# A change to a kernel

A Trainium2 kernel in raw Bass. Each change is traced through the code before it is run; then its result is given, and at the end why.

## The inputs

From the reference program:

~~~python
D_MODEL = 1024
BATCH = 1
SEQ = 1024
DEPTH = 1
D_POOL = D_MODEL
POOL_WINDOWS = (2, 4, 8, 16)
POOL_GROUPS = len(POOL_WINDOWS)
POOL_GROUP_WIDTH = D_POOL // POOL_GROUPS
D_SSM = D_MODEL
SSM_GROUP = 16
SSM_GROUPS = D_SSM // SSM_GROUP
SSM_STATE = 64
DT_MIN = 1e-3
DT_MAX = 1e-1
RMS_EPS = 1e-6
IN_SPLITS = (D_POOL, 2 * D_POOL, 2 * D_POOL + D_SSM, 2 * D_POOL + 2 * D_SSM,
             2 * D_POOL + 2 * D_SSM + D_MODEL)
IN_COLS = 2 * D_POOL + 2 * D_SSM + 2 * D_MODEL
kernel_name = 'hybrid_pool_s5_gated_block'
_drawn_inputs = setup_inputs
def setup_inputs(seed: int = 0) -> dict:
    key = jax.random.key(seed)
    ks = jax.random.split(key, 24)
    f32 = jnp.float32
    def nrm(k, shape, s):
        return jax.random.normal(k, shape, f32) * s
    G, P, H = SSM_GROUPS, SSM_STATE, SSM_GROUP
    n_idx = jnp.arange(P, dtype=f32)
    return {
        'x': nrm(ks[0], (BATCH, SEQ, D_MODEL), 1.0),
        'c': nrm(ks[1], (BATCH, D_MODEL), 1.0),
        'w_ada': nrm(ks[2], (DEPTH, D_MODEL, 3 * D_MODEL), 0.5 * D_MODEL ** -0.5),
        'b_ada': nrm(ks[3], (DEPTH, 3 * D_MODEL), 0.02),
        'norm_pre': 1.0 + nrm(ks[4], (DEPTH, D_MODEL), 0.02),
        'norm_post': 1.0 + nrm(ks[5], (DEPTH, D_MODEL), 0.02),
        'w_in': nrm(ks[6], (DEPTH, D_MODEL, IN_COLS), D_MODEL ** -0.5),
        'pool_w': nrm(ks[7], (DEPTH, POOL_GROUPS, POOL_GROUP_WIDTH, POOL_GROUP_WIDTH),
                      POOL_GROUP_WIDTH ** -0.5),
        'pool_scale': 1.0 + nrm(ks[8], (DEPTH, D_POOL), 0.02),
        'ssm_a_re': -0.5 + nrm(ks[9], (DEPTH, G, P), 0.01),
        'ssm_a_im': math.pi * n_idx + nrm(ks[10], (DEPTH, G, P), 0.01),
        'ssm_log_dt': jax.random.uniform(ks[11], (DEPTH, G), f32,
                                         math.log(DT_MIN), math.log(DT_MAX)),
        'ssm_b_re': nrm(ks[12], (DEPTH, G, P, H), (2 * H) ** -0.5),
        'ssm_b_im': nrm(ks[13], (DEPTH, G, P, H), (2 * H) ** -0.5),
        'ssm_c_re': nrm(ks[14], (DEPTH, G, H, P), P ** -0.5),
        'ssm_c_im': nrm(ks[15], (DEPTH, G, H, P), P ** -0.5),
        'ssm_d': nrm(ks[16], (DEPTH, G, H), 0.5),
        'glu_w': nrm(ks[17], (DEPTH, D_SSM, D_SSM), D_SSM ** -0.5),
        'glu_b': nrm(ks[18], (DEPTH, D_SSM), 0.02),
        'w_branch_pool': nrm(ks[19], (DEPTH, D_POOL, D_MODEL), D_POOL ** -0.5),
        'w_branch_ssm': nrm(ks[20], (DEPTH, D_SSM, D_MODEL), D_SSM ** -0.5),
        'w_out': nrm(ks[21], (DEPTH, D_MODEL, D_MODEL), D_MODEL ** -0.5),
    }
def setup_inputs(seed=0):
    import zlib
    import numpy as np
    out = dict(_drawn_inputs(seed))
    spreads = {}
    factors = {'norm_pre': 6.655,
     'norm_post': 22.46,
     'pool_scale': 25.821,
     'ssm_a_re': 64.0,
     'ssm_a_im': 43.256,
     'ssm_log_dt': 50.68,
     'ssm_b_re': 61.04,
     'ssm_b_im': 61.2,
     'ssm_c_re': 59.496,
     'ssm_c_im': 61.12,
     'glu_w': 6.216,
     'glu_b': 64.0}
    for name, (base, spread) in spreads.items():
        noise = np.random.default_rng([zlib.crc32(name.encode()), seed]).standard_normal(out[name].shape)
        drawn = base * np.exp(spread * noise) if base else spread * noise
        out[name] = __import__('jax').numpy.asarray(drawn.astype(out[name].dtype))
    for name, factor in factors.items():
        out[name] = (out[name] * factor).astype(out[name].dtype)
    return out
~~~

## The kernel

This version passes the check below. Parts that the changes do not touch are left out, as marked.

~~~python
from contextlib import ExitStack
import concourse.bass as bass
from concourse import mybir
from concourse.alu_op_type import AluOpType as ALU
ACT = mybir.ActivationFunctionType
F32 = mybir.dt.float32
F32R = mybir.dt.float32r
I32 = mybir.dt.int32
P = 128
D = 1024
KT = D // P
SEQ = 1024
CH = 8
NC = SEQ // CH
HALF = 512
G = 64
SG = 16
NS = 64
GB = P // SG
# ... lines 20 to 24 left out
TILE = 4096
# ... lines 26 to 89 left out
def half_pi_parts():
    unit = 10 ** 35
    rest, parts = 157079632679489661923132169163975144, []
    rest <<= 34
    for bits in (10, 22, 34):
        n = rest // (unit << (34 - bits))
        parts.append(n / 2 ** bits)
        rest -= n * (unit << (34 - bits))
    return parts + [rest / (unit << 34)]
class Steps:
    def __init__(self, eng, sem):
        self.eng, self.sem, self.k = eng, sem, 0
    def did(self, ins):
        ins.then_inc(self.sem, 1)
        self.k += 1
    def landed(self):
        self.eng.wait_ge(self.sem, self.k)
    def do(self, ins):
        self.did(ins)
        self.landed()
def build(nc, x, c_d, cols_d, consts_d, a_re_d, a_im_d, log_dt_d, bc_d, w_ada_d, wstream_d, pool_d, w_out_d, out):
    ctx = ExitStack()
    with ctx:
        def sem(name):
            return ctx.enter_context(nc.semaphore(name))
        def psum(name):
            return ctx.enter_context(nc.psum_tensor(name, [P, 2 * HALF], F32))
        cur = [-(-nc.sbuf_base // 64) * 64]
        def at(name, shape, offset, dt=F32):
            return nc.alloc_sbuf_tensor_at(name, shape, dt, offset=offset)
        def nbytes(shape):
            n = 4
            for s in shape[1:]:
                n *= s
            return -(-n // 32) * 32
        def new(name, shape, dt=F32):
            t = at(name, shape, cur[0], dt)
            cur[0] += nbytes(shape)
            return t
        big = [P, KT, SEQ]
        b_shape = [P, 4, 2, 4, HALF]
        bop_at = cur[0]
        bop = new("bop", b_shape, F32R)
        ada = at("ada", b_shape, bop_at)
        raw_at = cur[0]
        raw = [new(f"raw{s}", [P, KT, P]) for s in range(2)]
        w_hi_at = cur[0]
        w_hi = [new(f"w_hi{s}", [P, KT, P], F32R) for s in range(2)]
        w_lo_at = cur[0]
        w_lo = [new(f"w_lo{s}", [P, KT, P], F32R) for s in range(2)]
        squares = at("squares", [P, SEQ], raw_at + 3 * TILE)
        gt_at = cur[0]
        gt = [new(f"gt{s}", [P, SEQ]) for s in range(2)]
        mod_out = at("mod_out", [P, 2, D], gt_at)
        rt_at = cur[0]
# ... lines 145 to 152 stand in the diff
            return ap.rearrange("p (f m) -> p f m", f=2)
        h_full = [at(f"h_full{k}", [P, SEQ], a_at + (2 * (k % 4) + k // 4) * TILE) for k in range(KT)]
        t_hi = at("t_hi", [P, 4, 4, HALF], a_at, F32R)
        t_lo = at("t_lo", [P, 4, 4, HALF], b_at, F32R)
        t_f = at("t_f", [P, 4, 4, HALF], b_at)
        x_tok = at("x_tok", big, b_at)
        wx_hi = at("wx_hi", [P, KT, P], c_at + 5 * TILE, F32R)
        wx_lo = at("wx_lo", [P, KT, P], rt_at + TILE, F32R)
        coef = at("coef", [P, G, CF], c_at)
        pair_raw = [at("pair_raw0", [P, 2, KT, P], c_at), at("pair_raw1", [P, 2, KT, P], raw_at)]
        pair_first = at("pair_first", [P, 2, KT, P], rt_at)
        def pair_weights(j):
            return pair_raw[(j + 1) % 2] if j else pair_first
        r_shape = [P, 4, HALF]
        r_hi = [at("r_hi0", r_shape, c_at + 2 * TILE, F32R), at("r_hi1", r_shape, w_hi_at, F32R)]
        r_lo = [at("r_lo0", r_shape, c_at + 4 * TILE, F32R), at("r_lo1", r_shape, w_lo_at, F32R)]
        r_f = [at("r_f0", r_shape, c_at + 4 * TILE), at("r_f1", r_shape, w_lo_at)]
        y_hi = at("y_hi", big, a_at, F32R)
        y_lo = at("y_lo", big, c_at, F32R)
        y_raw = at("y_raw", big, b_at)
        m_hi, m_lo = y_hi, y_lo
        wo_raw = at("wo_raw", [P, KT, D], b_at)
        wo_lo = at("wo_lo", [P, KT, D], b_at, F32R)
        wo_hi_big = at("wo_hi", [P, KT, D], bop_at, F32R)
        wo_hi_first = [at(f"wo_hi{n}", [P, D], raw_at + o * TILE, F32R) for n, o in enumerate((2, 4, 1, 0))]
        wo_hi = [t[:, :] for t in wo_hi_first] + [wo_hi_big[:, n, :] for n in range(4, KT)]
        p1 = [0]
        def ssm(name, shape, dt=F32):
            t = at(name, shape, p1[0], dt)
            p1[0] += nbytes(shape)
            return t
        p1[0] = bop_at + 4 * TILE
        v = ssm("v", [P, GB, CH, SG])
        vt = ssm("vt", [P, GB, CH, SG])
        win_new = at("win_new", [P, GB, P], p1[0])
        cos_p = ssm("cos_p", [P, GB, NC])
        wout_new = at("wout_new", [P, GB, CH, SG], p1[0])
        sin_p = ssm("sin_p", [P, GB, NC])
        assert p1[0] <= bop_at + 8 * TILE
        p1[0] = c_at + 6 * TILE
        bc = ssm("bc", [P, 5, GB, SG])
        cf = ssm("cf", [P, GB, IO])
        assert p1[0] <= c_at + 7 * TILE
        p1[0] = c_at + 7 * TILE
        cfp = ssm("cfp", [P, GB, CF - IO])
        ks = ssm("ks", [P, GB, SG])
        dk = ssm("dk", [P, GB, SG])
        assert p1[0] <= c_at + 8 * TILE
        b12 = at("b12", [P, 4, HALF], bop_at + 6 * TILE)
        p1[0] = c_at
        win = ssm("win", [P, GB, P])
        u_in = [ssm("u_in0", [P, GB, NC])]
        pool_hi = ssm("pool_hi", [P, 2, SEQ], F32R)
        pool_lo = ssm("pool_lo", [P, 2, SEQ], F32R)
# ... lines 207 to 213 stand in the diff
        y_act = ssm("y_act", [P, GB, NC])
        cos_t, sin_t = [], []
        for s in range(2):
            cos_t.append(ssm(f"cos_t{s}", [P, GB, NC]))
            sin_t.append(ssm(f"sin_t{s}", [P, GB, NC]))
        pad = [P, CH, 1 + NC]
        pu, pa, pb = ssm("pu", pad), ssm("pa", pad), ssm("pb", pad)
        cos_pa, sin_pa = ssm("cos_pa", [P, GB, NC]), ssm("sin_pa", [P, GB, NC])
        vta = ssm("vta", [P, GB, CH, SG])
        zp_t = [t[:, :] for t in (gt[1], rt[1], gt[0], rt[0])]
# ... lines 224 to 230 stand in the diff
        mod_acc = new("mod_acc", [P, 2 * KT])
        g_col = new("g_col", [P, KT])
        s_col = new("s_col", [P, KT])
        gate_col = new("gate_col", [P, KT])
        glub = new("glub", [P, KT])
        r8 = new("r8", [P, KT, GB])
        stat = new("stat", [P, 6, 8])
        eye_c = at("eye_c", [P, GB, P + SG], cur[0])
        pw_raw = new("pw_raw", [P, 4, P])
        gate_row = at("gate_row", [P, D], cur[0])
        silu_row = at("silu_row", [P, D], cur[0])
        zs_t = [at("zs_t", [P, SEQ], cur[0]), gt[1]]
        pw_hi = new("pw_hi", [P, 4, P], F32R)
        pw_lo = new("pw_lo", [P, 4, P], F32R)
        assert cur[0] <= nc.sbuf_usable_end, cur[0]
        npre, b_ada = cols[:, 0:8], cols[:, 8:32]
        npost, pscale, glu_b = cols[:, 32:40], cols[:, 40:48], cols[:, 48:56]
        ident = consts[:, 0:128]
# ... lines 249 to 254 stand in the diff
        def bank_of(j, i):
            even = 1 - j % 2
            if i in (P5, P3):
                return (ps[0] if even else ps[1])[:, HALF * even:HALF * even + HALF]
            if i == P2:
                return ps[1][:, HALF:D] if j else psb[:, 0:HALF]
            return ps[0][:, 0:HALF] if even else psb[:, HALF:D]
        turned = [(psa, HALF * (g // 3) + (P + SG) * (g % 3)) for g in range(6)] + [(psb, (P + SG) * g) for g in range(2)]
        xt = [ps[0], ps[1], psb, psa, psb, psa, psb, psb]
        def scratch(name, shape):
            return nc.dram_tensor(name, shape, F32).ap()
        coef_d = scratch("coef_d", [KT, P, GB * CF])
        b12_d = scratch("b12_d", [4, P, HALF])
        win_d = scratch("win_d", [KT, P, SEQ])
        wout_d = scratch("wout_d", [KT, P, SEQ])
        cos_d = scratch("cos_d", [KT // 2, P, SEQ])
        sin_d = scratch("sin_d", [KT // 2, P, SEQ])
        k_d = scratch("k_d", [KT, SG, GB, CH, SG])
        u_d = scratch("u_d", [KT, P, SEQ])
        y_d = scratch("y_d", [KT, P, SEQ])
        m1_d = scratch("m1_d", [KT, P, SEQ])
        gs_d = scratch("gs_d", [KT, P, SEQ])
        gp_d = scratch("gp_d", [KT, P, SEQ])
        zs_d = scratch("zs_d", [KT, P, SEQ])
        gate_d = scratch("gate_d", [D])
        zp_d = scratch("zp_d", [KT, P, SEQ])
        pair_d = {"us": u_d, "gp": gp_d, "zs": zs_d, "zp": zp_d}
        def two(name):
            return [sem(name + "0"), sem(name + "1")]
        small_in, cols_in = sem("small_in"), sem("cols_in")
        ada_in = [sem(f"ada_in{q}") for q in range(KT)]
        tile_in = [sem(f"tile_in{n}") for n in range(KT)]
        raw_in, raw_free = two("raw_in"), two("raw_free")
        hi_done, mm_done = sem("hi_done"), sem("mm_done")
        job_out = two("job_out") + [sem("job_out2")]
        v_sums, par_in, xt_taken = sem("v_sums"), sem("par_in"), sem("xt_taken")
        c_in, silu_ready, mod_ready = sem("c_in"), sem("silu_ready"), sem("mod_ready")
        mod_acc_done = sem("mod_acc_done")
        xt_done, h_hi_done = sem("xt_done"), sem("h_hi_done")
        x_sums, x_var, x_root, x_scaled = sem("x_sums"), sem("x_var"), sem("x_root"), sem("x_scaled")
        h_ready, h_done = sem("h_ready"), sem("h_done")
        b12_stored, b12_in, b12_hi, b12_lo = (sem("b12_stored"), sem("b12_in"), sem("b12_hi"),
                                              sem("b12_lo"))
        t_made, t_hi_done, t_done = sem("t_made"), sem("t_hi_done"), sem("t_done")
        angle_ready, tabled = sem("angle_ready"), sem("tabled")
        dve_step, pool_step = sem("dve_step"), sem("pool_step")
        coef_ready, coef_stored, coef_in = sem("coef_ready"), sem("coef_stored"), sem("coef_in")
        cfp_in = sem("cfp_in")
        pair_in = two("pair_in")
        pair_sum, pair_hi, pair_lo = sem("pair_sum"), sem("pair_hi"), sem("pair_lo")
        st_done, func_done = sem("st_done"), sem("func_done")
        p1_copied, u2_copied, p5_copied = sem("p1_copied"), sem("u2_copied"), sem("p5_copied")
        c11_done, c12_done, c21_done, c22_done = sem("c11_done"), sem("c12_done"), sem("c21_done"), sem("c22_done")
        pair_stored = two("pair_stored")
        v_ready, eye_ready, a_done, win_ready, win_stored = (sem("v_ready"), sem("eye_ready"), sem("a_done"),
                                                          sem("win_ready"), sem("win_stored"))
        k_taken, k_ready, k_stored = sem("k_taken"), sem("k_ready"), sem("k_stored")
        wout_ready, wout_stored = sem("wout_ready"), sem("wout_stored")
        cos_ready, sin_ready, cos_stored, sin_stored = (sem("cos_ready"), sem("sin_ready"), sem("cos_stored"),
                                                        sem("sin_stored"))
        win_in, wout_in, taps_in, tables_in, u_loaded = (sem("win_in"), sem("wout_in"), sem("taps_in"),
                                                         two("tables_in"), two("u_loaded"))
        pads_ready, taps_zero = sem("pads_ready"), sem("taps_zero")
        x_done, swapped, x_taken = sem("x_done"), sem("swapped"), sem("x_taken")
        z_ready, z_used, sq_ready = sem("z_ready"), sem("z_used"), sem("sq_ready")
        y_done, y_taken, y_stored = sem("y_done"), sem("y_taken"), sem("y_stored")
        pw_in, pw_hi_done, pw_ready = sem("pw_in"), sem("pw_hi_done"), sem("pw_ready")
        pooled, pool_hi_done, pool_lo_done = sem("pooled"), sem("pool_hi_done"), sem("pool_lo_done")
        gs_stored = two("gs_stored")
        zs_stored = sem("zs_stored")
        y_loaded = [sem(f"y_loaded{w}") for w in range(4)]
        m1_stored = two("m1_stored")
        in_hi_done, in_lo_done = sem("in_hi_done"), sem("in_lo_done")
        gate_taken, gate_ready, gate_stored, row_in = (sem("gate_taken"), sem("gate_ready"),
                                                       sem("gate_stored"), sem("row_in"))
        reload_in = two("reload_in")
        gp_in, zs_in, zp_in = sem("gp_in"), two("zs_in"), sem("zp_in")
        gated, yz_done = sem("gated"), sem("yz_done")
        g_in = two("g_in")
        m_sum, m_hi_done, m_lo_done = sem("m_sum"), sem("m_hi_done"), sem("m_lo_done")
        o_sums, o_var, o_root, o_ready = sem("o_sums"), sem("o_var"), sem("o_root"), sem("o_ready")
        out_stored = two("out_stored")
        block = ctx.enter_context(nc.Block())
        def slot(u):
            return SLOT[JOB[u]]
        def evicted(u):
            return SLOT[:JOB[u] + 1].count(slot(u))
        x_view = x.rearrange("o (c t) d -> (o t) c d", t=CH)
        o_view = out.rearrange("o (c t) d -> (o t) c d", t=CH)
        def newton(steps, cols_, factor):
            tt, stt, ts = nc.vector.tensor_tensor, nc.vector.scalar_tensor_tensor, nc.vector.tensor_scalar
            var, root, r, t = stat[:, 1, cols_], stat[:, 2, cols_], stat[:, 3, cols_], stat[:, 4, cols_]
            steps.do(nc.vector.reciprocal(r, root))
            steps.do(tt(t, r, r, ALU.mult))
            steps.do(stt(t, t, -0.5, var, ALU.mult, ALU.mult))
            steps.do(stt(t, t, 1.5, r, ALU.add, ALU.mult))
            if factor != 1.0:
                steps.do(ts(t, t, factor, None, ALU.mult))
        MAGIC = 12582912.0
        par = {}
        off = c_at + 6 * TILE
        for nme in ["are", "aim", "ldt", "dt"]:
            par[nme] = at("par_" + nme, [P, G], off)[:, :]
            off += 4 * G
        wide = {}
        for nme in ["arg", "k", "r", "p", "q", "mag", "ang", "sn", "cs", "z", "cw", "sw2"]:
            wide[nme] = at("par_w_" + nme, [P, 2 * G], off)[:, :]
            off += 8 * G
        bits = at("par_bits", [P, 2 * G], off, I32)
        off += 8 * G
        assert off <= c_at + 8 * TILE
        off = b_at + 3 * TILE
        for nme in ["f_re", "f_im", "den", "num", "t1", "t2"]:
            par[nme] = at("par_" + nme, [P, G], off)[:, :]
            off += 4 * G
        pw_re, pw_im = at("pw_re", [P, G, 9], off), at("pw_im", [P, G, 9], off + 36 * G)
        off += 72 * G
        tmp_a, tmp_b = at("tmp_a", [P, G, 8], off), at("tmp_b", [P, G, 8], off + 32 * G)
        off += 64 * G
        assert off <= b_at + 6 * TILE
        off = b_at + 6 * TILE
# ... lines 376 to 382 left out
        assert off <= b_at + 8 * TILE
# ... lines 384 to 430 left out
        def reduced_angles(steps):
            do, stt = steps.do, nc.vector.scalar_tensor_tensor
            k, r, q = (wide[m] for m in ("k", "r", "q"))
            src = wide["ang"]
            for scale in (2048.0, 1.0):
                rounded(steps, k, src, 1.0 / (1.5707963267948966 * scale))
                for part in half_pi_parts():
                    do(stt(r, k, -part * scale, src, ALU.mult, ALU.add))
                    src = r
# ... lines 440 to 503 left out
        def powers(steps, *spans):
            do, tt, ts, cmul, square = s5_steps(nc.vector, steps)
            pr, pi = pw_re, pw_im
            def power(dst, src, by, n):
                wideb = lambda a: a[:, :, by:by + 1].broadcast_to((P, G, n))
                cmul(pr[:, :, dst:dst + n], pi[:, :, dst:dst + n], pr[:, :, src:src + n], pi[:, :, src:src + n],
# ... lines 510 to 536 left out
        def store_out(sp, t, n=0, part=slice(0, D)):
# ... lines 538 to 540 left out
        def _(sp):
# ... lines 542 to 565 left out
            for t in range(CH):
# ... lines 567 to 573 left out
                if t == 4:
                    sp.dma_start(consts[:, :], consts_d).then_inc(small_in, 16)
# ... lines 576 to 595 left out
            sp.dma_start(coef_d.rearrange("b p f -> p b f"),
                         coef[:, :, :].rearrange("p (b g) f -> p b (g f)", g=GB)).then_inc(coef_stored, 16)
            def load_cf(b):
                sp.dma_start(cf[:, :, :], coef_d[b].rearrange("p (g f) -> p g f", f=CF)[:, :, 0:IO]).then_inc(coef_in, 16)
                sp.dma_start(bc[:, :, :, :], bc_d[b].rearrange("p (q g h) -> p q g h", q=5, h=SG)).then_inc(coef_in, 16)
# ... lines 601 to 617 left out
                else:
                    sp.wait_ge(wout_ready, b + 1)
                    sp.dma_start(wout_d[b], wout_new[:, :, :, :].rearrange("p g t h -> p (g t h)")).then_inc(wout_stored, 16)
                    if b + 1 < KT:
                        load_cf(b + 1)
            def made_taps(chunk):
                if chunk is None or chunk[0] != "out":
                    return
                b = chunk[1]
                sp.wait_ge(k_ready, b + 1)
                for j in range(CH):
                    sp.dma_start(k_d[b][:, :, j, :], ks[SG * j:SG * j + SG, :, :]).then_inc(k_stored, 16)
            def store_pair(j):
                kind, a = PAIRS[j]
                sp.wait_ge(c21_done, j + 1)
                if kind == "us":
                    sp.wait_ge(c11_done, j + 1)
                    sp.wait_ge(c22_done, j + 1)
                    sp.wait_ge(c12_done, j + 1)
                else:
                    sp.wait_ge(func_done, 2 * (j - 3))
                sp.dma_start(pair_d[kind][a], gt[1 - j % 2][:, :]).then_inc(pair_stored[j % 2], 16)
                sp.dma_start(pair_d[kind][a + 1], rt[1 - j % 2][:, :]).then_inc(pair_stored[j % 2], 16)
            load_pair(1)
            sp.wait_ge(coef_stored, 16)
            load_cf(0)
            load_cfp(0)
            store_gs(7)
            sp.wait_ge(job_out[slot(("zs", 0))], evicted(("zs", 0)))
            sp.dma_start(zs_d[0], gt[0][:, :]).then_inc(zs_stored, 16)
            for j in range(NP):
                if (j - 1, "b") in CHUNK_AT:
                    made(CHUNK_AT[j - 1, "b"])
                if (j, "a") in CHUNK_AT:
                    made(CHUNK_AT[j, "a"])
                if j + 2 < NP:
                    load_pair(j + 2)
                if j == NP - 1:
                    pair_read(NP - 2)
                    sp.wait_ge(win_stored, 16 * KT)
                    sp.wait_ge(wout_stored, 16 * KT)
                    sp.wait_ge(cos_stored, 16 * (KT // 2))
                    sp.wait_ge(sin_stored, 16 * (KT // 2))
                    sp.wait_ge(a_done, KT)
                    for k in range(4):
                        sp.dma_start(b12[:, k, :], b12_d[k]).then_inc(b12_in, 16)
                    for p in (len(FIRST), len(FIRST) + 1):
                        sp.dma_start(raw[p % 2][:, :, :], wstream_d[HOST.index(USES[p])]).then_inc(raw_in[p % 2], 16)
                if 0 < j < NP - 1:
                    store_pair(j - 1)
                made_taps(CHUNK_AT.get((j, "a")))
            def load_win(b):
                sp.dma_start(win[:, :, :].rearrange("p g q -> p (g q)"), win_d[b]).then_inc(win_in, 16)
# ... lines 671 to 677 stand in the diff
                for t in range(CH):
                    sp.dma_start(taps[SG * t:SG * t + SG, :, 0:CH - t, :], k_d[b][:, :, t:CH, :]).then_inc(taps_in, 16)
            def load_tables(b):
                src = slice(NS * (b % 2), NS * (b % 2) + NS)
                for dst, table in ((cos_t[b % 2], cos_d[b // 2]), (sin_t[b % 2], sin_d[b // 2])):
                    for r in range(2):
                        sp.dma_start(dst[NS * r:NS * r + NS, :, :].rearrange("p g c -> p (g c)"), table[src]).then_inc(tables_in[b % 2], 16)
            def load_pw(i):
                sp.dma_start(pw_raw[:, :, :], pool_d[i]).then_inc(pw_in, 16)
            load_wout(0)
            pair_read(NP - 1)
            for s in range(2):
                sp.wait_ge(pair_stored[s], 32 * 2)
            load_win(0)
            load_u(0)
            sp.wait_ge(st_done, len(S_ORDER))
            load_tables(0)
            load_w(USE["up", 0] + 2)
            load_w(USE["up", 0] + 3)
            load_pw(0)
            sp.wait_ge(taps_zero, 1)
# ... lines 699 to 704 stand in the diff
                if not last:
# ... lines 706 to 715 stand in the diff
                    for n in (4, 5):
                        sp.dma_start(zp_t[n], zp_d[n]).then_inc(zp_in, 16)
                if m == 1:
                    sp.wait_ge(job_out[slot(("zs", 7))], evicted(("zs", 7)))
                    sp.dma_start(zs_d[7], zs_last).then_inc(zs_stored, 16)
                if m + 2 < KT:
                    sp.wait_ge(cos_stored, 16 * (m // 2 + 2))
                    sp.wait_ge(sin_stored, 16 * (m // 2 + 2))
                    sp.wait_ge(sq_ready, m + 1)
                    load_tables(m + 2)
                if m % 2 and not last:
                    sp.wait_ge(pw_ready, i + 1)
                    load_pw(i + 1)
                for u in FILL.get(m, ()):
                    if u != ("zp", 7):
                        load_w(USE[u] + 4)
            sp.wait_ge(mm_done, JOB["pp", 7] + 1)
            def load_gp(n):
                sp.dma_start(gt[0][:, :], gp_d[n]).then_inc(gp_in, 16)
            def load_zs(n):
                if n >= 2:
                    sp.wait_ge(yz_done, n - 1)
                sp.dma_start(zs_t[n % 2][:, :], zs_d[n]).then_inc(zs_in[n % 2], 16)
            def load_y(w):
                sp.wait_ge(y_stored, 16 * CH * (2 * w + 2))
                for n in (2 * w, 2 * w + 1):
                    sp.dma_start(y_raw[:, n, :], y_d[n]).then_inc(y_loaded[w], 16)
            p = USE["bp", 0]
            for s in range(2):
                sp.wait_ge(pair_stored[s], 32 * ((NP - 1 - s) // 2))
            sp.wait_ge(job_out[slot(("pp", 7))], evicted(("pp", 7)))
            sp.wait_ge(in_lo_done, 3)
            load_gp(0)
            sp.dma_start(silu_row[:, :], c_d).then_inc(c_in, 16)
            load_w(p + 3)
            sp.wait_ge(in_lo_done, KT)
            sp.wait_ge(zs_stored, 32)
            sp.wait_ge(sq_ready, KT)
            load_y(0)
            for n in range(KT):
                sp.wait_ge(job_out[slot(("bp", n))], evicted(("bp", n)))
                if n + 1 < KT:
                    load_gp(n + 1)
                load_w(p + n + 4)
                sp.dma_start(m1_d[n], rt[n % 2][:, :]).then_inc(m1_stored[n % 2], 16)
                if n == 0:
                    sp.wait_ge(silu_ready, 2)
                    load_zs(0)
                if n + 1 < 4:
                    load_y(n + 1)
                if n + 1 < KT:
                    load_zs(n + 1)
            for p in range(USE["bp", 0] + KT + 4, USE["bs", 3]):
# ... lines 769 to 807 left out
        def _(act):
# ... lines 809 to 834 left out
            def h_of(k):
                if k < 2:
                    act.wait_ge(xt_done, XT_ORDER.index(k) + 1)
                    src = xt[k]
                else:
                    act.wait_ge(xt_taken, k - 1)
                    src = h_full[k]
                act.wait_ge(mod_ready, 2 * k + 2)
                fn(h_full[k][:, :], src[:, :], ACT.Identity, bias=s_col[:, k:k + 1],
# ... lines 844 to 865 left out
            fn(eye_c[:, :, 0:P], ident.unsqueeze(1).broadcast_to((P, GB, P)), ACT.Copy).then_inc(eye_ready, 1)
            def evac(u, dst, func, **kw):
                act.wait_ge(mm_done, JOB[u] + 1)
                src = ps[slot(u)][:, :]
                if len(dst.shape) == 3:
                    src = src.rearrange("p (t c) -> p t c", c=NC)
                fn(dst, src, func, **kw).then_inc(job_out[slot(u)], 1)
# ... lines 873 to 893 left out
            def pair_high(j, i):
# ... lines 895 to 907 left out
                src = {P1: u[:, 0, 0:4, :], P2: u[:, 0, 4:8, :], P4: u[:, 1, 4:8, :]}.get(i)
                if src is None:
                    src = r_f[o // 4][:, o % 4, :].rearrange("p (k m) -> p k m", m=P)
                fn(r_hi[o // 4][:, o % 4, :].rearrange("p (k m) -> p k m", m=P), src, ACT.Copy).then_inc(pair_hi, 1)
# ... lines 912 to 944 left out
            def prep_out(chunk):
# ... lines 946 to 951 left out
                six = psa[:, :].rearrange("p (a n) -> p a n", a=2)[:, :, 0:3 * (P + SG)].rearrange("p a (g n) -> p a g n", g=3)
                two_ = psb[:, 0:2 * (P + SG)].rearrange("p (g n) -> p g n", g=2)
                fn(win_new[:, 0:6, :].rearrange("p (a g) q -> p a g q", a=2), six[:, :, :, 0:P], ACT.Copy)
                fn(win_new[:, 6:GB, :], two_[:, :, 0:P], ACT.Copy).then_inc(win_ready, 1)
                act.wait_ge(k_stored, 16 * CH * b)
                fn(ks[:, 0:6, :].rearrange("p (a g) h -> p a g h", a=2), six[:, :, :, P:P + SG], ACT.Copy)
                fn(ks[:, 6:GB, :], two_[:, :, P:P + SG], ACT.Copy).then_inc(k_taken, 1)
# ... lines 959 to 1002 left out
            def swap_x(m):
# ... lines 1004 to 1006 left out
                fn(sw2[0:NS, :], psa[NS:P, :], ACT.Copy)
                fn(sw2[NS:P, :], psa[0:NS, :], ACT.Copy, scale=-1.0).then_inc(swapped, 1)
# ... lines 1009 to 1012 left out
            def y_out(m):
                act.wait_ge(y_done, m + 1)
                act.wait_ge(y_stored, 16 * CH * m)
                fn(y_act[:, :, :].rearrange("p g c -> p (g c)"), psb[:, :], ACT.Gelu_apprx_tanh).then_inc(y_taken, 1)
            def store_y(m):
                act.wait_ge(y_taken, m + 1)
                dst = y_d[m].rearrange("(g h) (t c) -> t h g c", h=SG, t=CH)
                for r in range(CH):
                    act.dma_start(dst[CH - 1 - r], y_act[SG * r:SG * r + SG, :, :]).then_inc(y_stored, 16)
            def pool_high(m):
# ... lines 1023 to 1026 left out
                fn(pool_hi[:, m % 2, :].rearrange("p (t c) -> p t c", c=NC), (pb if i % 2 == 0 else pa)[:, :, 1:],
# ... lines 1028 to 1078 left out
            fn(psb[:, :], silu_row[:, :], ACT.Silu).then_inc(silu_ready, 1)
# ... lines 1080 to 1133 left out
        def _(dve):
# ... lines 1135 to 1268 left out
            def in_weights(b):
# ... lines 1270 to 1273 left out
                did(tt(vt4, bcast(cf[:, :, 8:16], 3, SG), bcast(bc[:, 1, :, :], 2, CH), ALU.mult))
                did(ts(eye_c[:, :, P:P + SG], bc[:, 2, :, :], sign, None, ALU.mult))
                do(tt(v[:, :, :, :], bcast(cf[:, :, 0:8], 3, SG), bcast(bc[:, 0, :, :], 2, CH), ALU.mult))
                tt(v[:, :, :, :], v[:, :, :, :], vt4, ALU.add).then_inc(v_ready, 1)
            def out_weights(b):
# ... lines 1279 to 1282 left out
                did(tt(dk[96:P, :, :], bc[96:P, 4, :, :], dmask[96:P, :].unsqueeze(1).broadcast_to((32, GB, SG)),
                       ALU.mult))
                did(tt(vt4, bcast(cf[:, :, 24:32], 3, SG), bcast(bc[:, 3, :, :], 2, CH), ALU.mult))
                do(tt(w, bcast(cf[:, :, 16:24], 3, SG), bcast(bc[:, 2, :, :], 2, CH), ALU.mult))
# ... lines 1287 to 1322 left out
            def pair_low(j, i):
                dve.wait_ge(pair_hi, W_POS[j, i] + 1)
                full, lo, hi = ring_lo(j, i)
                src = {P1: (0, 0), P2: (0, 4), P4: (1, 4)}.get(i)
                if src is not None:
                    full = quarter(j, *src)
# ... lines 1329 to 1384 left out
            nc.vector.memset(taps[:, :, :, :], 0.0).then_inc(taps_zero, 1)
# ... lines 1386 to 1391 left out
            def rotate_in(m):
                dve.wait_ge(tables_in[m % 2], 64 * (m // 2) + 64)
                dve.wait_ge(swapped, 2 * m + 1)
                did(tt(flat(sw), flat(sw), flat(sin_t[m % 2]), ALU.mult))
                tt(flat(st), psa[:, :], flat(cos_t[m % 2]), ALU.mult).then_inc(x_taken, 1)
# ... lines 1397 to 1399 left out
            def scans(m):
                for g in range(GB):
                    ins = nc.vector.tensor_tensor_scan(st[:, g, :], r8[:, m, g:g + 1].broadcast_to((P, NC)),
                                                       st[:, g, :], 0.0, ALU.mult, ALU.add)
                    if g < GB - 1:
                        did(ins)
                ins.then_inc(z_ready, 1)
            def rotate_out(m):
# ... lines 1408 to 1413 left out
                tt(sq[:, :, 1:NC], st[:, :, 0:NC - 1], sw[:, :, 0:NC - 1], ALU.subtract).then_inc(sq_ready, 1)
            def pooled_in(m):
                return pb if m // 2 % 2 == 0 else pa
            def pooling(m):
# ... lines 1418 to 1422 left out
                for l in range(i + 1):
# ... lines 1424 to 1426 left out
                    do(tt(o[:, 0:d, 1:], s[:, 0:d, 1:], s[:, CH - d:, 0:NC], ALU.add))
# ... lines 1428 to 1430 left out
                do(tt(pfix[:, :, :], first(s), inv_n[:, i, :, :], ALU.mult))
                tt(first(o), pfix[:, :, :], first(pu), ALU.subtract).then_inc(pooled, 1)
            def pool_low(m):
                dve.wait_ge(pool_hi_done, m + 1)
                tt(pool_lo[:, m % 2, :].rearrange("p (t c) -> p t c", c=NC), pooled_in(m)[:, :, 1:],
                   pool_hi[:, m % 2, :].bitcast(F32).rearrange("p (t c) -> p t c", c=NC),
# ... lines 1437 to 1487 left out
            def gate_sum(n):
# ... lines 1489 to 1492 left out
                stt(psa[:, :], raw[p % 2][:, :, :].rearrange("p k m -> p (k m)"), 1.0, psb[:, :], ALU.mult, ALU.mult,
# ... lines 1494 to 1533 left out
            def merge(n):
                q, last = n % 2, n == KT - 1
                if last:
# ... lines 1537 to 1544 left out
                if last:
# ... lines 1546 to 1555 left out
            for t in range(CH):
                one = slice(t, t + 1)
                last = t == CH - 1
# ... lines 1559 to 1562 left out
                if not last:
# ... lines 1564 to 1583 left out
        def _(pe):
            mm = nc.tensor.matmul
# ... lines 1586 to 1588 left out
            def k_step(u, k, x_hi, x_lo, order=range(KT)):
                p = USE[u]
                hi, lo = (wx_hi, wx_lo) if p == 2 else (w_hi[p % 2], w_lo[p % 2])
                for q, (a, b) in enumerate(((hi, x_hi), (hi, x_lo), (lo, x_hi))):
                    for f in range(2):
                        last = mm(ps[slot(u)][:, f * HALF:f * HALF + HALF], a[:, k, :], b(k, f),
                                  start=k == order[0] and q == 0, stop=k == order[-1] and q == 2)
                return last
# ... lines 1597 to 1600 left out
            def product(u, xs, split=None, between=None):
                begin(u)
                for k in range(KT):
# ... lines 1604 to 1607 left out
                    last = k_step(u, k, *xs)
                last.then_inc(mm_done, 1)
            def transposed(k, tiles):
                if k >= 4:
                    pe.wait_ge(xt_taken, 5 if k == 7 else k - 3)
                for t in tiles:
                    if k == XT_ORDER[0]:
                        pe.wait_ge(x_scaled, t + 1)
                    last = mm(xt[k][:, t * P:t * P + P], x_tok[:, t, k * P:k * P + P], diag[:, t, :],
                              start=True, stop=True)
                if CH - 1 in tiles:
                    last.then_inc(xt_done, 1)
            def step(n, k):
# ... lines 1621 to 1628 left out
                last = k_step(u, k, *h)
                if k == KT - 1:
                    last.then_inc(mm_done, 1)
# ... lines 1632 to 1648 left out
            def part_a(chunk):
# ... lines 1650 to 1657 left out
                for g in range(GB):
                    vg = v[:, g, :, :].rearrange("p j h -> p (j h)")
                    bank, at_ = turned[g]
                    last = mm(bank[:, at_:at_ + P + SG], vg, eye_c[:, g, :], start=True, stop=True)
                last.then_inc(a_done, 1)
            def half_product(j, i):
# ... lines 1664 to 1675 left out
                elif i == P6:
                    pe.wait_ge(p1_copied, j + 1)
                elif i == P5:
                    if j >= 2:
                        pe.wait_ge(c12_done, j - 1)
                    else:
                        pe.wait_ge(job_out[j], SLOT[:len(FIRST)].count(j))
                elif i == P7:
                    pe.wait_ge(u2_copied, j + 1)
                elif i == P4:
                    pe.wait_ge(c22_done, j + 1)
                else:
                    pe.wait_ge(p5_copied, j + 1)
                bank = bank_of(j, i)
                adds = i in (P6, P7, P4, P3)
                wide_b = {P1: 0, P2: 2, P3: 3}.get(i)
                for k in range(4):
                    if wide_b is None:
                        n = {P5: 0, P6: 1, P7: 2, P4: 3}[i]
                        b_hi, b_lo = t_hi[:, k, n, :], t_lo[:, k, n, :]
                    else:
                        b_hi, b_lo = (bop[:, wide_b, q, k, :] for q in range(2))
                    w = slice(k * P, k * P + P)
                    a_hi, a_lo = r_hi[o // 4][:, o % 4, w], r_lo[o // 4][:, o % 4, w]
                    for q, (a, b) in enumerate(((a_hi, b_hi), (a_hi, b_lo), (a_lo, b_hi))):
                        last = mm(bank, a, b, start=k == 0 and q == 0 and not adds, stop=k == 3 and q == 2,
                                  skip_group_check=adds)
                last.then_inc(st_done, 1)
            for j in range(NP):
                half_product(j, P1)
                half_product(j, P2)
                if j == 0:
                    pe.wait_ge(t_done, 4)
                part_a(CHUNK_AT.get((j - 1, "b")))
                if j:
                    half_product(j - 1, P4)
                    half_product(j - 1, P3)
                part_a(CHUNK_AT.get((j, "a")))
                half_product(j, P6)
                half_product(j, P5)
                half_product(j, P7)
            turn0, order0 = ("up", 0), (4, 5, 6, 7, 0, 1, 2, 3)
            begin(turn0)
            pe.wait_ge(c21_done, NP - 1)
            pe.wait_ge(c12_done, NP - 1)
            for k in order0[:2]:
                k_step(turn0, k, *h, order0)
            half_product(NP - 1, P4)
            half_product(NP - 1, P3)
            for k in order0[2:]:
                if k == 0:
                    pe.wait_ge(b12_lo, 1)
                last = k_step(turn0, k, *h, order0)
            last.then_inc(mm_done, 1)
            def part_b(m):
                pe.wait_ge(win_in, 16 * m + 16)
# ... lines 1732 to 1738 stand in the diff
                pe.wait_ge(wout_in, 16 * m + 16)
                pe.wait_ge(taps_in, 16 * CH * m + 16 * CH)
                pe.wait_ge(y_taken, m)
# ... lines 1742 to 1748 stand in the diff
                last.then_inc(y_done, 1)
            def pool_product(n):
                u = ("pp", n)
                q = n % 2
                pe.wait_ge(job_out[slot(u)], evicted(u) - 1)
                for k in range(2):
                    for p, (a, b) in enumerate(((pw_hi, pool_hi), (pw_hi, pool_lo), (pw_lo, pool_hi))):
                        for f in range(2):
                            last = mm(ps[slot(u)][:, f * HALF:f * HALF + HALF], a[:, 2 * q + k, :],
                                      b[:, k, f * HALF:f * HALF + HALF],
                                      start=k == 0 and p == 0, stop=k == 1 and p == 2)
                last.then_inc(mm_done, 1)
            def pool_pair_ready(i):
                pe.wait_ge(pw_ready, i + 1)
                pe.wait_ge(pool_lo_done, 2 * i + 2)
            pe.wait_ge(k_taken, KT)
            for m in range(KT):
                even = m % 2 == 0
                if m:
                    product(("up", m), h)
                part_b(m)
                if even and m:
                    pool_pair_ready(m // 2 - 1)
                    pool_product(m - 2)
                    pool_product(m - 1)
                if m and m < KT - 1:
                    part_c(m - 1)
                if m == 0:
                    pe.wait_ge(c11_done, NP)
                    pe.wait_ge(c12_done, NP)
                for u in FILL.get(m, ()):
                    product(u, h)
            part_c(KT - 2)
            pool_pair_ready(3)
            pool_product(6)
            pool_product(7)
            for n in range(KT):
                product(("bp", n), h, 0 if n == 0 else None, between=(lambda: part_c(KT - 1)) if n == 1 else None)
            y = plain(y_hi, y_lo)
            for n in range(KT):
                product(("gl", n), y, KT if n == 0 else None)
            for n in range(KT):
                product(("bs", n), h, 2 * KT if n == 0 else None)
            def out_tile(t, k, f, first, final):
                for q, (a, b) in enumerate(((m_hi, wo_hi[k]), (m_hi, wo_lo[:, k, :]), (m_lo, wo_hi[k]))):
                    ins = mm(ps[slot(("out", t))][:, f * HALF:f * HALF + HALF], a[:, k, t * P:t * P + P],
                             b[:, f * HALF:f * HALF + HALF], start=first and q == 0, stop=final and q == 2)
                return ins
            for t in range(CH):
                pe.wait_ge(job_out[slot(("out", t))], evicted(("out", t)) - 1)
                if t < CH - 1:
                    for k in range(KT):
                        if t == 0:
# ... lines 1802 to 1811 left out
def kernel(x, c, w_ada, b_ada, norm_pre, norm_post, w_in, pool_w, pool_scale,
# ... lines 1813 to 1823 left out
    win = tiles(w_in[0])
    u_pool, z_pool, u_ssm, z_ssm, g_pool, g_ssm = (win[KT * q:KT * q + KT] for q in range(6))
# ... lines 1826 to 1843 left out
    consts = np.zeros((P, 232), np.float32)
    consts[:, 0:128] = np.eye(P)
    consts[:, 128] = np.where(np.arange(P) < NS, 1.0, -1.0)
    for q, w in enumerate(WINDOWS):
        consts[:, 129 + 4 * q:133 + 4 * q] = [1.0 if (2 << l) <= w else 0.0 for l in range(LEVELS)]
        consts[:, 145 + q] = 1.0 / w
        for t in range(CH):
            for ch in range(2):
                consts[:, 149 + 16 * q + 2 * t + ch] = 1.0 / min(w, 8 * ch + t + 1)
    for h in range(SG):
        consts[P - SG + h, 213 + h] = 1.0
# ... lines 1855 to 1858 left out
    d_all = np.broadcast_to(np.asarray(ssm_d[0]), (P, G, SG))
    bcs = np.stack([stack(b_re, b_im), stack(b_im, b_re), stack(c_re, c_im), stack(c_im, c_re), d_all], 1)
    bcs = bcs.reshape(P, 5, KT, GB * SG).transpose(2, 0, 1, 3).reshape(KT, P, 5 * GB * SG)
    arrays = {
        "x": x, "c": np.broadcast_to(np.asarray(c[0]), (P, D)), "cols": cols, "consts": consts,
# ... lines 1864 to 1869 left out
    args = [nc.dram_tensor(k, a.shape, mybir.dt.from_np(a.dtype), kind="ExternalInput").ap()
            for k, a in arrays.items()]
    args.append(nc.dram_tensor("out", (1, SEQ, D), F32, kind="ExternalOutput").ap())
# ... lines 1873 to 1875 left out
~~~

## The check

Each version is built for the chip and then run in the instruction-level simulator with its race detector on. The run must end, and the outputs must be finite and agree with the reference within bounds. A version can fail by a data race, a semaphore race, a deadlock, NaN or inf, wrong values, a read of memory that it has not written, or a refusal by the build. The simulator fills memory that was never written with NaN and refuses most reads of bytes that still belong to an earlier tile. The race detector takes semaphore waits and drains, with what follows from them, as order. Queue order serves between TensorE's matmuls and transposes, except in the row-tile case below; on another engine it does not order a compute instruction's write after an earlier compute instruction's read, whatever the distance. It also counts as data races, when nothing orders them, two engines on one PSUM bank and 32-partition quadrant, reads included; two matmuls from different row tiles of one tiling mode into one bank and quadrant; and two Pool instructions in which different Q7 cores both read or both write the same 16 partitions, the cores being counted from each operand's start partition. A wait on an engine's compute instruction covers its earlier compute instructions. Most reads of SBUF or PSUM bytes last written under another tensor's name are refused, padding included.

## Change 1, to the kernel above

~~~diff
--- before.py
+++ after.py
@@ -145,8 +145,8 @@
         rt = [new(f"rt{s}", [P, SEQ]) for s in range(2)]
         diag = at("diag", [P, CH, P], rt_at)
         a_at = cur[0]
-        b_at, c_at = a_at + 8 * TILE, a_at + 16 * TILE
-        cur[0] = a_at + 24 * TILE
+        b_at, c_at = a_at + 8 * TILE, a_at + 16 * TILE + 96
+        cur[0] = c_at + 8 * TILE
         def hb(q, k):
             return bop[:, 2 * (k // 4):2 * (k // 4) + 2, q, k % 4, :]
         def halves(ap):
@@ -207,7 +207,7 @@
         wout = ssm("wout", [P, GB, CH, SG])
         taps = ssm("taps", [P, GB, CH, SG])
         p1[0] = a_at
-        u_in.append(ssm("u_in1", [P, GB, NC]))
+        u_in += [ssm("u_in1", [P, GB, NC]), ssm("u_in2", [P, GB, NC])]
         st = ssm("st", [P, GB, NC])
         sw = ssm("sw", [P, GB, NC])
         sq = ssm("sq", [P, GB, NC])
@@ -224,7 +224,6 @@
         zp_t += [t[:, :, :].rearrange("p g c -> p (g c)") for t in (cos_pa, sin_pa)]
         zp_t += [vta[:, :, :, :].rearrange("p g t h -> p (g t h)"), pu[:, :, :].rearrange("p t c -> p (t c)")[:, 0:SEQ]]
         zs_last = zp_t[6]
-        pfix = ssm("pfix", [P, CH, 2])
         assert p1[0] <= c_at, p1[0]
         cols = new("cols", [P, 56])
         consts = new("consts", [P, 232])
@@ -249,6 +248,7 @@
         sign = consts[:, 128:129]
         inv_n = consts[:, 149:213].rearrange("p (g t c) -> p g t c", t=CH, c=2)
         dmask = consts[:, 213:229]
+        pfix = consts[:, 129:145].rearrange("p (t c) -> p t c", c=2)
         psa = psum("psa")
         ps = [psum("ps0"), psum("ps1"), psa]
         psb = psum("psb")
@@ -671,7 +671,7 @@
             def load_u(b):
                 src = u_d[b].rearrange("(g h) (t c) -> t h g c", h=SG, t=CH)
                 for t in range(CH):
-                    sp.dma_start(u_in[b % 2][SG * t:SG * t + SG, :, :], src[t]).then_inc(u_loaded[b % 2], 16)
+                    sp.dma_start(u_in[b % 3][SG * t:SG * t + SG, :, :], src[t]).then_inc(u_loaded[b % 2], 16)
             def load_wout(b):
                 sp.dma_start(wout[:, :, :, :].rearrange("p g t h -> p (g t h)"), wout_d[b]).then_inc(wout_in, 16)
             def load_taps(b):
@@ -699,6 +699,7 @@
             load_taps(0)
             load_u(1)
             load_tables(1)
+            load_u(2)
             for m in range(KT):
                 i, last = m // 2, m == KT - 1
                 sp.wait_ge(x_done, m + 1)
@@ -706,10 +707,10 @@
                     load_win(m + 1)
                 if m:
                     sp.wait_ge(y_done, m)
-                    if not last:
-                        load_u(m + 1)
                     load_wout(m)
                     load_taps(m)
+                    if m + 2 < KT:
+                        load_u(m + 2)
                 load_w(USE["up", m] + 4)
                 if m == 2:
                     sp.wait_ge(pair_stored[(NP - 3) % 2], 32 * ((NP - 1) // 2))
@@ -1732,7 +1733,7 @@
                 pe.wait_ge(u_loaded[m % 2], 16 * CH * (m // 2) + 16 * CH)
                 pe.wait_ge(x_taken, m)
                 for g in range(GB):
-                    last = mm(psa[:, g * P:g * P + P], win[:, g, :], u_in[m % 2][:, g, :], start=True, stop=True)
+                    last = mm(psa[:, g * P:g * P + P], win[:, g, :], u_in[m % 3][:, g, :], start=True, stop=True)
                 last.then_inc(x_done, 1)
             def part_c(m):
                 pe.wait_ge(sq_ready, m + 1)
@@ -1742,7 +1743,7 @@
                 if m == 0:
                     pe.wait_ge(c21_done, NP)
                 for g in range(GB):
-                    mm(psb[:, g * P:g * P + P], taps[:, g, :, :].rearrange("p r h -> p (r h)"), u_in[m % 2][:, g, :],
+                    mm(psb[:, g * P:g * P + P], taps[:, g, :, :].rearrange("p r h -> p (r h)"), u_in[m % 3][:, g, :],
                        start=True, stop=False)
                     last = mm(psb[:, g * P:g * P + P], wout[:, g, :, :].rearrange("p r h -> p (r h)"), sq[:, g, :],
                               start=False, stop=True)
~~~

### Trace

**Step 1. The diff, hunk by hunk.**
- `c_at` becomes `a_at + 16 * TILE + 96`, and `cur[0]` ends at `c_at + 8 * TILE`. Every buffer at `c_at` moves 96 bytes.
- `u_in` gains `u_in2` in the arena that starts at `a_at`. `st`, `sw`, `sq`, `y_act`, the tables, pads, `cos_pa`, `sin_pa` and `vta` move up one TILE.
- `pfix` leaves the arena and becomes a view of `consts[:, 129:145]`.
- `load_u` writes `u_in[b % 3]`. Its semaphore stays `u_loaded[b % 2]`.
- The prologue issues `load_u(2)` after `load_tables(1)`.
- In the loop, `load_u(m + 1)` is replaced by `load_u(m + 2)`, guarded by `m + 2 < KT` and placed after `load_taps(m)`.
- `part_b` and `part_c` read `u_in[m % 3]`.

**Step 2. Does the arena still end at or below `c_at`?**
One `[P, GB, NC]` tile is 8·128·4 = 4096 bytes. The list is `u_in1`, `u_in2`, `st`, `sw`, `sq`, `y_act` (6 TILE), then four tables (10). Each pad is 8·129·4 = 4128, so three give 3 TILE + 96 (13 TILE + 96). `cos_pa`, `sin_pa` and `vta` bring it to 16 TILE + 96. The assert `p1[0] <= c_at` is met with equality.

**Step 3. Does the whole of SBUF still fit?**
`bop` is 4·2·4·512·4 = 65536 bytes, or 16 TILE. `raw`, `w_hi`, `w_lo`, `gt` and `rt` are 10 TILE. The three regions are 24 TILE + 96. That is 50 TILE + 96 = 204896.

The small tensors follow: `cols` 224, `consts` 928, `mod_acc` 64, four of 32, `r8` 256 and `stat` 192, together 1792. The three `pw_*` tensors are 6144. The sum is 212832 above the rounded base, against 212736 before.

The Trainium skill's page on SBUF gives about 208 KiB usable, or 212992, which leaves 160 bytes for the base. The value of `nc.sbuf_base` is not printed. A base of 128 or less fits; this is a small open risk and not a printed failure.

**Step 4. Is `pfix` inside `consts` legal and written first?**
`consts[:, 129:145]` has 16 columns, which `"p (t c)"` with c = 2 makes `[P, 8, 2]`, the old shape. It is fp32 at a multiple of 4 bytes. The printed order in `pooling` is `do(tt(pfix[:, :, :], first(s), inv_n[...]))` and then the read of `pfix`, with the wait inside `do` between them.

The columns held the level flags `2 << l <= w`. The printed names take 0:128, 128, 149:213 and 213:229, so no printed line reads 129:145. The left-out lines of `pooling` could do so. `consts` is loaded once, at t == 4, and the name of the bytes is unchanged.

**Step 5. Does moving the arena break an overlay?**
The `u_in2` bytes, `a_at + TILE` to `a_at + 2 * TILE`, lay under `t_hi`. SP passes `wait_ge(st_done, len(S_ORDER))` before `load_u(2)`, so the matmuls that read `t_hi` have finished.

Later, `y_raw[0]` and `y_raw[1]` lie on `cos_t1` and `sin_t1`. `load_y(0)` follows `wait_ge(sq_ready, KT)`, after the last table read. The early use of `vta` is in left-out lines, so its new overlay cannot be closed here.

**Step 6. Is a `u_in` slot free when it is refilled?**
At m = 1, SP has waited `y_done` 1, so `part_c(0)` has finished with slot 0, and `load_u(3)` writes slot 0. At m = 4, `y_done` 4 covers `part_c(3)`, and `load_u(6)` refills slot 0, last holding u 3. At m = 5, `y_done` 5 frees slot 1 for `load_u(7)`. At m = 6 and m = 7 the guard is false. Every index from 0 to 7 is loaded once, and the slots are sound.

**Step 7. Do the counts on `u_loaded` still tell the loads apart?**
There are three slots but two semaphores. `u_loaded[0]` serves u 0, 2, 4 and 6. Each load is eight DMAs of 16, or 128. `part_b(0)` waits `16 * CH * (0 // 2) + 16 * CH` = 128, and `part_b(2)` waits 256.

SP now issues, in order, `load_u(0)`, the wait on `st_done`, `load_tables(0)`, two `load_w`, `load_pw(0)`, the wait on `taps_zero`, `load_taps(0)`, `load_u(1)`, `load_tables(1)` and `load_u(2)`. Only then comes the first `sp.wait_ge(x_done, 1)`.

Does any wait between `load_u(0)` and `load_u(2)` prove that u 0 has landed?
- `st_done` is raised by `half_product`, and the last of those is issued inside `turn0`, before `part_b(0)`.
- `taps_zero` comes from a VectorE memset of `taps`.
- The bodies of `load_w` and `load_taps` are partly left out. The printed waits on `u_loaded` are in `part_b` alone, and the first printed signal after one of them is `x_done`. SP waits for that only after `load_u(2)`.

Nothing printed therefore orders the landing of u 0 before the increments of u 2.

**Step 8. Can the order of the queue save it?**
The Trainium skill's DMA page says that completion is not FIFO per issuing engine. It also says that two DMAs in flight sharing one semaphore can let a wait pass before the first has fully landed. Here u 0 and u 2 can together put up to 256 on `u_loaded[0]` while PE waits for 128. For instance, seven DMAs of u 0 and one of u 2 give 128. `part_b(0)` would then read 16 partitions of `u_in[0]` whose data has not landed.

The issue gap makes this unlikely in time, but it gives no order.

**Step 9. Was this open before, and do later loads share the fault?**
Before, `load_u(2)` was issued at m = 1 behind `x_done` 2 and `y_done` 1. Both follow `part_b(0)`, which had already consumed the 128.

The later loads keep that property. `load_u(3)` comes after `x_done` 2, so `part_b(1)` has passed 128 on `u_loaded[1]`. `load_u(4)` comes after `x_done` 3, so `part_b(2)` has passed 256 on `u_loaded[0]`. `load_u(7)` comes after `x_done` 6, which covers u 5. Only the prologue's `load_u(2)` is loose.

**Step 10. Weighing.**
The fault printed in full is in step 7: the wait for 128 on `u_loaded[0]` can be met by increments of either u 0 or u 2, and no wait on SP separates the two loads. A detector that follows semaphore order finds this on any schedule, since the order is missing regardless of timing. The stale read of `u_in[0]` is its consequence.

Space at the top of SBUF and the moved overlays are weaker doubts. The forecast is a semaphore race on `u_loaded[0]`.

Verdict before the run: it fails with a semaphore race (chance of passing: 7 in 100).

### Result

The version failed with a semaphore race.

~~~text
SemaphoreRace: SP (I-569) increments semaphore 192:u_loaded0 from 128 to 144 and is not ordered after PE (I-6193)'s wait for it >= 128, which can be met by SP (I-530) (incremented it to 16), SP (I-531) (incremented it to 32), SP (I-532) (incremented it to 48), SP (I-533) (incremented it to 64), SP (I-534) (incremented it to 80), SP (I-535) (incremented it to 96), SP (I-536) (incremented it to 112), SP (I-537) (incremented it to 128) and also by SP (I-531) (incremented it to 32), SP (I-532) (incremented it to 48), SP (I-533) (incremented it to 64), SP (I-534) (incremented it to 80), SP (I-535) (incremented it to 96), SP (I-536) (incremented it to 112), SP (I-537) (incremented it to 128) and this update: on hardware the wait may pass after either.
~~~

## Trying a fix

Step 7 found this: SP's I-569 raises `u_loaded0` from 128 to 144 as the first DMA of `load_u(2)`, while I-530 to I-537 are `load_u(0)`. The repair can order u 2 after `part_b(0)`'s wait; SP's `x_done` 1 supplies that without another semaphore or changed counts.

~~~diff
--- before.py
+++ after.py
@@ -700,5 +700,4 @@
             load_u(1)
             load_tables(1)
-            load_u(2)
             for m in range(KT):
                 i, last = m // 2, m == KT - 1
@@ -710,6 +709,6 @@
                     load_wout(m)
                     load_taps(m)
-                    if m + 2 < KT:
-                        load_u(m + 2)
+                if m + 2 < KT:
+                    load_u(m + 2)
                 load_w(USE["up", m] + 4)
                 if m == 2:
~~~

At m = 0 `load_u(2)` now follows `x_done` 1, so PE has passed its wait for 128. Later loads keep both their `x_done` and `y_done` waits, every index is still loaded once, and slot 2 has no earlier reader. No space is added. The remaining risk is a second fault that the first one hid: the moved `cos_pa`, `sin_pa` and `vta`, or a left-out reader of the flag columns under `pfix`. A pass is more likely than not. Chance of passing: 77 in 100.

The patched version passed the check.

The pass confirms that holding `load_u(2)` behind `x_done` 1 removes the race, and no fault hidden behind it showed; the patched version was not run on a chip. This is a cure: PE has passed its wait before u 2 can count. It gives up u 2's start in the prologue, while the three slots and the later loads stay. A wait for `x_done` 1 before the prologue's `load_u(2)` would have been another place.

## Why change 1 failed

An increment that a wait did not count is safe when it is ordered after that wait, or after the increments that the wait counted. I-569 had neither order. The Trainium skill's DMA page gives the hazard: two DMAs in flight on one semaphore can let the wait pass before the first has landed. Before the change, u 2 was loaded at m = 1, behind `x_done` 2. A chip could be harmed, since `part_b(0)` could read `u_in[0]` early (not run).

The trace in hindsight. The forecast was right. Step 7 decided it, with steps 8 and 9 showing the mixed count of 128 and that the later loads are guarded. One aside in step 7 is false: "The bodies of `load_w` and `load_taps` are partly left out". The body of `load_taps` is printed in full, one DMA loop with no wait; `load_w` alone is left out. Steps 4 and 5 left doubts on unseen lines, and step 3 on the unprinted `nc.sbuf_base`. The failing version was built, and the patched version, with the same layout, passed, so the space, the `pfix` view and the moved overlays are settled for the check.

To carry over. When a load is moved earlier, check for each wait on its semaphore that does not count it that its increments are ordered after that wait, or after the increments that the wait counted. A semaphore of its own for each slot in flight is one way to keep the loads apart.
